# Hybrid block of state-space, delta-rule and convolution branches with gated projections

A Trainium2 kernel in Tile, and a series of changes to it. Each change is traced through the code, then its result is given.

The kernel normalises the tokens into `xh` and `xl`, a high and a low F32R part, and then runs a list of projection jobs (`run_jobs`) on PE woven with the mixing generators `dn_mix`, `sdg_mix` and `sd_mix`. The mixers and the jobs of `sc_jobs` leave the branch results in DRAM tiles: `opd` quarters for the delta-rule branch, `y_sd` and `rin_d` for the SSD branch, and `conv` for the short convolution. Generators such as `sums` and `right_x` are advanced one step at a time beside the main work, and build the operand sums that the second part needs. That part walks through `groups` of seven phases each, a seven-product block scheme for the gates, the branch projections and the output projection, with PSUM tiles `y` and `z` and SBUF slots shared by tag. Order comes from the dependences of tiles in SBUF, PSUM and DRAM as the code writes and reads them, so a reader must stand after its writer in the code.

## The inputs

The reference program's inputs, by name, type and shape:

~~~text
x: float32 [1, 1024, 1024]
meta_tokens: float32 [16, 1024]
norm_pre: float32 [1, 1024]
norm_post: float32 [1, 1024]
w_in: float32 [1, 1024, 13856]
ssd_conv_w: float32 [1, 4, 1536]
ssd_conv_b: float32 [1, 1536]
ssd_dt_bias: float32 [1, 16]
ssd_a_log: float32 [1, 16]
ssd_d: float32 [1, 16]
ssd_norm: float32 [1, 1024]
sc_conv_w: float32 [1, 3, 1024]
dn_conv_w: float32 [1, 4, 3072]
dn_dt_bias: float32 [1, 8]
dn_a_log: float32 [1, 8]
dn_norm: float32 [1, 128]
w_branch: float32 [1, 3, 1024, 1024]
w_out: float32 [1, 1024, 1024]
~~~

## The kernel

This version passes the check below. Parts that the changes do not touch are left out, as marked.

~~~python
from contextlib import ExitStack
import concourse.bass as bass
import concourse.tile as tile
from concourse import mybir
from concourse.masks import make_identity
from concourse._compat import with_exitstack
F32 = mybir.dt.float32
F32R = mybir.dt.float32r
F16 = mybir.dt.float16
AF = mybir.ActivationFunctionType
ALU = mybir.AluOpType
PSUM = bass.MemoryType.PSUM
DRAM = bass.MemoryType.DRAM
P = 128
D = 1024
KT = D // P
SEQ = 1024
META = 16
TK = META + SEQ
HALO = 4
XO, XW = 48, 1088
HALF = 512
EPS = 1e-6
NCH = 1 + SEQ // P
C_SZ, C_SX, C_SB, C_SC, C_DT = 0, 1024, 2048, 2304, 2560
C_CB, C_CC, C_CH, C_CG = 2576, 3600, 4624, 5648
C_Q, C_K, C_V, C_DZ = 6672, 7696, 8720, 9744
C_DB, C_DA, C_G = 10768, 10776, 10784
SSD_H, DN_H = 16, 8
NDEC = SSD_H + DN_H
NSM = NDEC + DN_H
LEVELS = 7
PS_DENSE, PS_MIX = 3, 4
ORDER = (2, 1, 0)
HK = KT // 2
GAPS = {"sm": 1.0, 8: 2.3, 7: 2.0, 6: 1.75, 5: 1.45, "s0": 2.0, "sd": 2.4, "sx": 2.0, "sg": 2.0, "sl": 2.6}
class Block:
    def __init__(self, i, l, n, t0, c0):
        self.i, self.l, self.n, self.t0, self.c0 = i, l, n, t0, c0
        self.w = l * n
        self.toks = slice(t0, t0 + l * n)
        self.outs = slice(t0 - META, t0 - META + l * n)
        self.chunks = slice(c0, c0 + n)
        self.levels = l.bit_length() - 1
    def tok(self, j):
        return slice(self.t0 + j * self.l, self.t0 + (j + 1) * self.l)
    def out(self, j):
        return slice(self.t0 - META + j * self.l, self.t0 - META + (j + 1) * self.l)
    def col(self, j):
        return slice(j * self.l, (j + 1) * self.l)
    def split(self, ap):
        return ap.rearrange("p (c f) -> p c f", c=self.n)
# ... lines 53 to 55 left out
BLOCKS = (B0, B1, B2)
BIG = (B1, B2)
def three(t0):
    n = TK - t0
    b = n // 6 * 2
    return [(t0, n - 2 * b), (t0 + n - 2 * b, b), (t0 + n - b, b)]
TWO = [(META, HALF), (META + HALF, HALF)]
# ... lines 63 to 68 left out
):
    nc = tc.nc
    V, A, GP, PE, DMA = nc.vector, nc.scalar, nc.gpsimd, nc.tensor, nc.sync
    w_in, w_branch, w_out = w_in[0], w_branch[0], w_out[0]
    x, out = x[0], out[0]
    def hand_pool(name, bufs=1, **kw):
        st = ExitStack()
        return st.enter_context(tc.tile_pool(name=name, bufs=bufs, reuse_waits="tile", **kw)), st
    pers = ctx.enter_context(tc.tile_pool(name="pers", bufs=1))
# ... lines 78 to 81 left out
    dram = ctx.enter_context(tc.tile_pool(name="dram", bufs=1, space=DRAM))
    def mt(name):
        return psm.tile([P, 512], F32, tag="m", name=name)
    y_sd = [dram.tile([P, SEQ], F32, name=f"y_sd{i}") for i in range(KT)]
    cum_d = dram.tile([NDEC, TK], F32, name="cum_d")
    OPS = ("11", "n21", "t2", "t3", "t1", "t4", "22")
    opd = {s: {o: dram.tile([P, HK, HALF], F32, name=f"{s}_{o}") for o in OPS}
           for s in ("x", "dn", "sc", "sd", "wo")}
    conv = {(i, j): dram.tile([P, HK, HALF], F32, name=f"conv{i}{j}") for i in range(2) for j in range(2)}
    def quarters(s, i, j):
        return [opd[s][n] for n in {(0, 0): ("11",), (0, 1): ("t1", "t3"), (1, 0): ("n21",), (1, 1): ("22",)}[i, j]]
    def background(eng, *args, **kw):
        tc.keep_in_program_order(eng.dma_start(*args, **kw))
    def sums(s, straight=None):
        o = dict(opd[s], **(straight or {}))
        for dst, a, b in (("t1", None, "11"), ("t3", None, "22"), ("t2", "t1", "22"), ("t4", "t2", "n21")):
            if a:
                background(GP, o[dst], o[a])
                yield 0
            background(GP, o[dst], o[b], accum_op=ALU.add, max_dma_last_dim=2048)
            yield 0
    rin_d = [dram.tile([1, SEQ], F32, name=f"rin_d{g}") for g in range(2)]
    ident = pers.tile([P, P], F32, name="ident")
    make_identity(nc, ident)
    eps = pers.tile([P, 1], F32, name="eps")
    V.memset(eps, EPS)
    warm = pers.tile([P, 1], F32, name="warm")
    A.activation(warm, eps, AF.Sqrt)
    snw = pers.tile([P, KT], F32, name="snw")
    nsnw = pers.tile([P, KT], F32, name="nsnw")
    xh, xl = (xp.tile([P, KT, XW], F32R, name=n, align_bytes=256)[:, :, XO:XO + TK] for n in ("xh", "xl"))
    jobs, raws, splits = [], {}, {}
    def load_raw(i):
        if i < len(jobs) and i not in raws:
            raw = wp.tile([P, KT, P], F32, tag="wraw", name=f"raw{i}")
            DMA.dma_start(raw, jobs[i][0].rearrange("(k p) f -> p k f", p=P))
            raws[i] = raw
    def split(i):
        if i < len(jobs) and i not in splits:
            load_raw(i)
            w = wp.tile([P, 2, KT, P], F32R, tag="w", name=f"w{i}")
            wh, wl = w[:, 0], w[:, 1]
            A.copy(wh, raws[i])
            V.tensor_tensor(wl, raws[i], wh.bitcast(F32), ALU.subtract)
            splits[i] = (wh, wl)
    def run_jobs(i0, i1):
        for i in range(i0, i1):
            split(i)
            load_raw(i + 1)
            w = splits.pop(i)
            for n, cost in enumerate(jobs[i][1](w)):
                if n == 10:
                    split(i + 1)
                    load_raw(i + 2)
                yield cost
    def dense(w, rh, rl, groups, use, m=P, name="d"):
        wh, wl = w
        for gi, (c0, n) in enumerate(groups):
            ps = psd.tile([P, 512], F32, tag="d", name=f"{name}{gi}")
# ... lines 141 to 149 left out
            yield 3 * n
    def weave(mix, n_dense, gap):
        i0 = weave.done
        weave.done = i0 + n_dense
# ... lines 154 to 168 left out
    gain = pool.tile([P, D], F32, name="gain", tag="sca", bufs=1)
    ntile = (TK + P - 1) // P
    def norm_load(i):
        n = min(P, TK - i * P)
        xt = pool.tile([P, D], F32, name=f"xt{i}", tag="tm", bufs=3)
        if i == 0:
            DMA.dma_start(xt[META:], x[0:P - META, :])
            DMA.dma_start(xt[:META], meta)
            GP.dma_start(gain, norm_pre.broadcast_to([P, D]))
        else:
            DMA.dma_start(xt[:n], x[i * P - META:i * P - META + n, :])
        return xt, n
    def norm_tile(i, xt, n):
        sq = pool.tile([P, D], F32, name=f"sq{i}", tag="zT", bufs=2)
        rs = pool.tile([P, 1], F32, name=f"rs{i}", tag="rs", bufs=3)
# ... lines 184 to 199 left out
    identh = cst.tile([P, P], F16, name="identh")
    tri = cst.tile([P, P], F32, name="tri")
    masks = cst.tile([P, LEVELS, P], F16, name="masks")
    cols = cst.tile([P, 256], F32, name="cols")
    dcol = cst.tile([P, KT], F32, name="dcol")
    cmean = cst.tile([P, P], F32, name="cmean")
    cmeanr = cst.tile([P, P], F32R, name="cmeanr")
    eps2 = cst.tile([P, 1], F32, name="eps2")
    ndnw = cst.tile([P, 1], F32, name="ndnw")
    def constants():
# ... lines 210 to 216 left out
        for n in range(LEVELS):
            m = 1 << n
            nb = P // (2 * m)
            mk0 = pool.tile([P, P], F32, tag="R", name=f"mk{n}", bufs=2)
# ... lines 221 to 230 left out
        rows0 = pool.tile([P, P], F32, tag="vn", name="rows0", bufs=2)
        rows1 = pool.tile([P, P], F32, tag="vn", name="rows1", bufs=2)
# ... lines 233 to 250 left out
    def dn_cw(k, t):
        c = k * 24 + t
        return cols[:, c:c + 1]
    def sc_cw(k, t):
        c = 96 + k * 8 + t
        return cols[:, c:c + 1]
    def sd_cw(k, t):
        c = 128 + k * 12 + t
        return cols[:, c:c + 1]
    def sd_cb(t):
        return cols[:, 176 + t:177 + t]
    dnw = cols[:, 196:197]
    dt_tm = cst.tile([P, NCH, SSD_H], F32, name="dt_tm")
    beta = cst.tile([P, NCH, DN_H], F32, name="beta")
    nbeta = cst.tile([P, NCH, DN_H], F32, name="nbeta")
    ncum = cst.tile([P, NCH, NDEC], F32, name="ncum")
    necum = cst.tile([P, NCH, NDEC], F32, name="necum")
    edec = cst.tile([P, NCH, NDEC], F32, name="edec")
    etot = cst.tile([P, NCH, NDEC], F32, name="etot")
    sm_parts = {}
    def scalars_load():
        wraw = pool.tile([P, KT, NSM], F32, name="smw", tag="AH128", bufs=2)
        for c0, o0, n in ((C_DT, 0, SSD_H), (C_DA, SSD_H, DN_H), (C_DB, NDEC, DN_H)):
            DMA.dma_start(wraw[:, :, o0:o0 + n], w_in[:, c0:c0 + n].rearrange("(k p) f -> p k f", p=P))
        bias = pool.tile([P, NSM], F32, name="smbias", tag="S", bufs=2)
# ... lines 276 to 278 left out
        alog = pool.tile([P, NDEC], F32, name="alog", tag="S", bufs=2)
        DMA.dma_start(alog[:, 0:SSD_H], ssd_a_log.broadcast_to([P, SSD_H]))
        DMA.dma_start(alog[:, SSD_H:NDEC], dn_a_log.broadcast_to([P, DN_H]))
        swa = pool.tile([P, KT, 2, NSM], F32R, name="swa", tag="XU128", bufs=2)
        swb = pool.tile([P, KT, 2, NSM], F32R, name="swb", tag="XU128", bufs=2)
# ... lines 284 to 287 left out
        sp = pool.tile([2 * NSM, TK], F32, name="sproj", tag="vT", bufs=1)
        add2 = pool.tile([2 * NSM, NSM], F32, name="add2", tag="vn", bufs=2)
        V.tensor_tensor(add2, ident[:2 * NSM, 0:NSM], ident[:2 * NSM, NSM:2 * NSM], ALU.add)
        sm_parts.update(bias=bias, alog=alog, sp=sp, add2=add2)
        def products():
            for gi, (c0, n) in enumerate(three(0)):
                o = psd.tile([P, 512], F32, tag="d", name=f"sm{gi}")[:2 * NSM, :n]
                for k in range(KT):
                    PE.matmul(o, lhsT=swa[:, k].rearrange("p a f -> p (a f)"), rhs=xh[:, k, c0:c0 + n],
                              start=k == 0, stop=False)
                    PE.matmul(o, lhsT=swb[:, k].rearrange("p a f -> p (a f)"), rhs=xl[:, k, c0:c0 + n],
                              start=False, stop=k == KT - 1)
                    if k < KT - 1:
                        yield 2 * n
                A.copy(sp[:, c0:c0 + n], o)
                yield 2 * n
        return products()
    def scalars():
        bias, alog, sp, add2 = (sm_parts[n] for n in ("bias", "alog", "sp", "add2"))
        def t(name, tag, dt=F32):
            return pool.tile([P, NCH, NDEC], dt, name=name, tag=tag + "128", bufs=2)
# ... lines 309 to 313 left out
        v = pool.tile([P, NCH, NSM], F32, name="smv", tag="F128", bufs=2)
# ... lines 315 to 322 left out
        ea = pool.tile([P, NDEC], F32, name="smea", tag="vn", bufs=2)
# ... lines 324 to 365 left out
    def big(name, tag, bufs, n=TK):
        return pool.tile([P, n], F32, name=name, tag=tag, bufs=bufs)
    def tmp(name, n=TK + HALO):
        return pool.tile([P, n], F32, name=name, tag="t", bufs=5)
    def tmaj(name):
        return pool.tile([P, NCH, P], F32, name=name, tag="tm", bufs=3)
    def sq_mat(b, name, tag, bufs, dt=F32):
        return pool.tile([b.l, b.n, b.l], dt, name=f"{name}_{b.i}", tag=f"{tag}{b.l}", bufs=bufs)
    def conv_job(cw, dst, t0, name, bias=None):
        def go(w):
            raw = tmp(name + "raw")
# ... lines 377 to 391 left out
        return go
    def act_job(dst, name, fn=AF.Silu):
        def go(w):
            yield from dense(w, xh, xl, TWO,
                             lambda o, c0, n: A.activation(dst[:, c0 - META:c0 - META + n], o, fn), name=name)
        return go
    def lazy(col, fn):
        jobs.append((w_in[:, col:col + P], fn))
    def cum_row(hd, name):
        r = tmp(name)
        DMA.dma_start(r[:, :TK], cum_d[hd:hd + 1, :].broadcast_to([P, TK]))
        return r
    def decay(row, hd, b, name):
        f = sq_mat(b, name, "F", 2)
        V.tensor_tensor(f, b.split(row[:b.l, b.toks]), ncum[:b.l, b.chunks, hd:hd + 1].broadcast_to([b.l, b.n, b.l]),
                        ALU.add)
        GP.affine_select(out=f, in_=f, pattern=[[0, b.n], [1, b.l]], compare_op=ALU.is_ge, fill=-30000.0, base=0,
                         channel_multiplier=-1)
        A.activation(f, f, AF.Exp)
        return f
    def to_tm(src, b, name, t0=0):
        ps = mt(f"{name}{b.i}")
        for j in range(b.n):
            tk = b.tok(j)
            PE.transpose(ps[:b.l, j * P:(j + 1) * P], src[:, tk.start - t0:tk.stop - t0], ident)
        return ps[:b.l, :b.n * P].rearrange("p (c f) -> p c f", f=P)
    def dn_jobs(h, tiles):
        n = f"dn{h}"
        def k(w):
            kq = tiles["kq"] = pool.tile([P, 2, TK], F32, name=n + "kq", tag="kq", bufs=2)
            tiles["k"], tiles["q"] = kq[:, 0, :], kq[:, 1, META:]
            yield from conv_job(lambda i: dn_cw(i, 8 + h), tiles["k"], 0, n + "k")(w)
        def q(w):
            yield from conv_job(lambda i: dn_cw(i, h), tiles["q"], META, n + "q")(w)
        def z(w):
            tiles["z"] = big(n + "z", "zT", 2, SEQ)
            yield from act_job(tiles["z"], n + "z")(w)
        def v(w):
            tiles["v"] = big(n + "v", "vT", 1)
            yield from conv_job(lambda i: dn_cw(i, 16 + h), tiles["v"], 0, n + "v")(w)
        lazy(C_K + h * P, k)
        lazy(C_Q + h * P, q)
        lazy(C_DZ + h * P, z)
        lazy(C_V + h * P, v)
    def dn_mix(h, tiles):
# ... lines 437 to 443 left out
        rn = pool.tile([P, NCH], F32, name=n + "rn", tag="rn", bufs=2)
# ... lines 445 to 471 left out
        PT, Y, AH, AL, XU = {}, {}, {}, {}, {}
        def idb(b):
            return identh[:b.l, None, :b.l].broadcast_to([b.l, b.n, b.l])
        for b in BLOCKS:
# ... lines 476 to 499 left out
            XU[b] = pool.tile([b.l, 2 * b.w + b.l], F16, name=f"{n}XU{b.i}", tag=f"XU{b.l}", bufs=2)
            yield 1500
        def U(b):
            return b.split(XU[b][:, 0:b.w])
        def X(b):
            return b.split(XU[b][:, b.w:2 * b.w])
        def parity(ap, m, odd):
            return ap.rearrange("p (q h i) -> p q h i", h=2, i=m)[:, :, odd, :]
        def both(b, m):
            pair = XU[b][:, 0:2 * (b.w + m)].rearrange("p (u r) -> p u r", u=2)[:, :, 0:b.w]
            return pair.rearrange("p u (q h i) -> p u q h i", h=2, i=m)[:, :, :, 0, :]
        def masked(b, lv):
            c = sq_mat(b, f"{n}C{lv}", "C", 4, F16)
            V.tensor_tensor(c, AH[b], masks[:b.l, lv:lv + 1, :b.l].broadcast_to([b.l, b.n, b.l]), ALU.mult)
            return c
        C = {b: masked(b, 0) for b in BLOCKS}
# ... lines 516 to 523 left out
        for lv in range(1, LEVELS):
            m = 1 << lv
            todo = [b for b in BLOCKS if lv < b.levels]
            Z = {}
# ... lines 528 to 554 left out
        E = {}
# ... lines 556 to 575 left out
        S = None
        tail = []
        for b in BLOCKS:
            po = None if b is B0 else psm.tile([P, 512], F32, tag="o", name=f"{n}o{b.i}", bufs=1)
            for j in range(b.n):
                c = b.c0 + j
                if S is None:
                    R = vtm[:b.l, c, :]
                else:
                    pks = mt(f"{n}ks{c}")
                    PE.matmul(pks[:b.l, :P], lhsT=kT[:, b.tok(j)], rhs=S, start=True, stop=True)
                    R = pool.tile([P, P], F32, name=f"{n}R{c}", tag="R", bufs=2)
# ... lines 588 to 591 left out
                vn = pool.tile([P, P], F32, name=f"{n}vn{c}", tag="vn", bufs=2)
# ... lines 593 to 595 left out
                if c < NCH - 1:
                    psu = mt(f"{n}su{c}")
                    PE.matmul(psu[:, :P], lhsT=kd[:b.l, c, :], rhs=vn[:b.l], start=True, stop=True)
                    Sn = pool.tile([P, P], F32, name=f"{n}S{c}", tag="S", bufs=2)
# ... lines 600 to 607 left out
                S = Sn
# ... lines 609 to 611 left out
            osq = pool.tile([P, HALF], F32, name=f"{n}osq{b.i}", tag="An128", bufs=2)
            A.activation(osq, po, AF.Square)
            GP.tensor_tensor(osq, osq, qT[:, b.outs], ALU.add)
            oh = pool.tile([P, HALF], F32R, name=f"{n}oh{b.i}", tag="PT128", bufs=2)
            A.copy(oh, osq)
            ol = pool.tile([P, HALF], F32R, name=f"{n}ol{b.i}", tag="ol", bufs=2)
            GP.tensor_tensor(ol, osq, oh.bitcast(F32), ALU.subtract)
            V.scalar_tensor_tensor(zT[:, b.outs], po, dnw if h // HK == b.i - 1 else ndnw, zT[:, b.outs],
                                   ALU.mult, ALU.mult)
            tail.append((b, osq, oh, ol))
        yield 4500
        for b, osq, oh, ol in tail:
            pm = mt(f"{n}ms{b.i}")
            PE.matmul(pm, lhsT=cmeanr, rhs=oh, start=True, stop=False)
            PE.matmul(pm, lhsT=cmeanr, rhs=ol, start=False, stop=True)
            A.activation(osq, pm, AF.Sqrt, bias=eps2)
            V.reciprocal(osq, osq)
            V.tensor_tensor(zT[:, b.outs], zT[:, b.outs], osq, ALU.mult)
            yield 1500
        for j in range(2):
            for dst in quarters("dn", h // HK, j):
                DMA.dma_start(dst[:, h % HK, :], zT[:, j * HALF:(j + 1) * HALF])
    def sc_jobs(t):
        n = f"sc{t}"
        tl = {}
        h0 = META - 2
        def c(w):
            tl["c"] = tmp(n + "c")
            yield from dense(w, xh, xl, three(h0), lambda o, c0, m: A.copy(tl["c"][:, c0:c0 + m], o), name=n + "c")
        def hh(w):
            ch = tl["c"]
            yield from dense(w, xh, xl, three(h0),
                             lambda o, c0, m: V.tensor_tensor(ch[:, c0:c0 + m], o, ch[:, c0:c0 + m], ALU.mult),
                             name=n + "h")
            acc = tl["a"] = big(n + "a", "sca", 1, SEQ)
            V.tensor_scalar(acc, ch[:, h0:h0 + SEQ], sc_cw(0, t), None, ALU.mult)
            for k in range(1, 3):
                V.scalar_tensor_tensor(acc, ch[:, h0 + k:h0 + k + SEQ], sc_cw(k, t), acc, ALU.mult, ALU.add)
            for j in range(2):
                (GP if t == KT - 1 else DMA).dma_start(conv[t // HK, j][:, t % HK, :], acc[:, j * HALF:(j + 1) * HALF])
        return (C_CC + t * P, c), (C_CH + t * P, hh)
    pairs = {}
    def pair(i):
        if i not in pairs:
            pairs[i] = pool.tile([P, 2, TK], F32, name=f"pair{i}", tag="kq", bufs=2)
        return pairs[i]
    def sdg_jobs(g, grp):
        n = f"sg{g}"
        def bj(w):
            grp["B"] = big(n + "B", "vT", 1)
            yield from conv_job(lambda i: sd_cw(i, 8 + g), grp["B"], 0, n + "B", sd_cb(8 + g))(w)
        def cj(w):
            grp["C"] = pair(g)[:, 0, :]
            yield from conv_job(lambda i: sd_cw(i, 10 + g), grp["C"], META, n + "C", sd_cb(10 + g))(w)
        lazy(C_SB + g * P, bj)
        lazy(C_SC + g * P, cj)
    def sd_jobs(t, tiles):
        n = f"sd{t}"
        def xj(w):
            tiles["x"] = pair(t % 2)[:, 1, :]
            yield from conv_job(lambda i: sd_cw(i, t), tiles["x"], 0, n + "x", sd_cb(t))(w)
        def zj(w):
            tiles["z"] = big(n + "z", "zT", 2, SEQ)
            tiles["r"] = [cum_row(2 * t + a, f"{n}r{a}") for a in range(2)]
            yield from act_job(tiles["z"], n + "z")(w)
        lazy(C_SX + t * P, xj)
        lazy(C_SZ + t * P, zj)
    def sdg_mix(g, grp):
        n = f"sg{g}"
        BT, CT = grp["B"], grp["C"]
        Btm = grp["Btm"] = tmaj(n + "Btm")
        cb = grp["cb"] = {}
        for b in BLOCKS:
            pb = to_tm(BT, b, n + "pb")
            A.copy(Btm[:b.l, b.chunks, :], pb)
            yield 1000
            if b is B0:
                continue
            pc = mt(f"{n}cb{b.i}")
            for j in range(b.n):
                PE.matmul(pc[:, b.col(j)], lhsT=BT[:, b.tok(j)], rhs=CT[:, b.out(j)], start=True, stop=True)
            cb[b] = sq_mat(b, n + "cb", "An", 2)
            A.copy(cb[b], b.split(pc))
            yield 750
    def sd_mix(t, grp, tiles):
# ... lines 697 to 700 left out
        if t % 4 == 0:
            grp["sqa"] = {b: pool.tile([P, b.w], F32, name=f"sqa{t}_{b.i}", tag="Y128", bufs=2) for b in BIG}
# ... lines 703 to 706 left out
        def per_head(src, b):
            return src[:b.l, b.chunks, h0:h0 + 2].unsqueeze(3).broadcast_to([b.l, b.n, 2, 64])
        def heads(ap):
            return ap.rearrange("p c (a b) -> p c a b", a=2)
        H = {b: pool.tile([P, b.n, P], F32, name=f"{n}H{b.i}", tag="XU128", bufs=2) for b in BIG}
        for b in BLOCKS:
# ... lines 713 to 735 left out
            if b is not B0:
                G = []
                for a in range(2):
                    f = decay(rows[a], h0 + a, b, f"{n}F{a}")
                    A.activation(ec[a * 64:(a + 1) * 64, b.outs], rows[a][a * 64:(a + 1) * 64, b.toks], AF.Exp)
                    V.tensor_tensor(f, f, cb[b], ALU.mult)
                    G.append(f)
                    yield 2600
                po = psm.tile([P, 512], F32, tag="o", name=f"{n}o{b.i}", bufs=1)
                for j in range(b.n):
                    PE.matmul(po[:, b.col(j)], lhsT=H[b][:, j, :], rhs=CT[:, b.out(j)], start=True, stop=True)
            if b is B0:
                continue
            pdg = mt(f"{n}dg{b.i}")
            for j in range(b.n):
                for a in range(2):
                    sl = slice(a * 64, (a + 1) * 64)
                    PE.matmul(pdg[sl, b.col(j)], lhsT=xd[:, b.c0 + j, sl], rhs=G[a][:, j, :], start=True, stop=True)
            V.tensor_tensor(ec[:, b.outs], po, ec[:, b.outs], ALU.mult)
            V.scalar_tensor_tensor(xT[:, b.toks], xT[:, b.toks], dcol[:, t:t + 1], pdg, ALU.mult, ALU.add)
            V.tensor_tensor(xT[:, b.toks], xT[:, b.toks], ec[:, b.outs], ALU.add)
            V.tensor_tensor(zT[:, b.outs], xT[:, b.toks], zT[:, b.outs], ALU.mult)
            yield 600
        A.dma_start(y_sd[t], zT)
        for b in BIG:
            if t % 4 == 0:
                A.activation(sqa[b], zT[:, b.outs], AF.Square)
            else:
                sq = pool.tile([P, b.w], F32, name=f"{n}sq{b.i}", tag="PT128", bufs=2)
                A.activation(sq, zT[:, b.outs], AF.Square)
                V.tensor_tensor(sqa[b], sqa[b], sq, ALU.add)
        if t % 4 == 3:
            yield 3000
            for b in BIG:
                ps = mt(f"{n}ms{b.i}")
                sh = pool.tile([P, b.w], F32R, name=f"{n}sh{b.i}", tag="PT128", bufs=2)
                A.copy(sh, sqa[b])
                sl = pool.tile([P, b.w], F32R, name=f"{n}sl{b.i}", tag="ol", bufs=2)
                V.tensor_tensor(sl, sqa[b], sh.bitcast(F32), ALU.subtract)
                PE.matmul(ps, lhsT=cmeanr, rhs=sh, start=True, stop=False)
                PE.matmul(ps, lhsT=cmeanr, rhs=sl, start=False, stop=True)
                A.activation(sqa[b], ps, AF.Sqrt, bias=eps, scale=P / 512)
                V.reciprocal(sqa[b][0:1, :], sqa[b][0:1, :])
                A.dma_start(rin_d[t // 4][:, b.outs], sqa[b][0:1, :])
    def right_x():
        for i in range(2):
            for j in range(2):
                ts = slice(META + j * HALF, META + (j + 1) * HALF)
                for u in range(2):
                    ks = slice(i * HK + 2 * u, i * HK + 2 * u + 2)
                    t = tmp(f"xr{i}{j}{u}")[:, :SEQ].rearrange("p (k t) -> p k t", k=2)
                    h, l = xh[:, ks, ts].bitcast(F32), xl[:, ks, ts].bitcast(F32)
                    if i == j:
                        V.tensor_tensor(t, h, l, ALU.add)
                    else:
                        V.scalar_tensor_tensor(t, h, -1.0, l, ALU.mult, ALU.subtract)
                    for dst in quarters("x", i, j):
                        background(A, dst[:, 2 * u:2 * u + 2, :], t)
                    yield 0
    def turns(*gens):
        gens = list(gens)
        while gens:
            for g in list(gens):
                if next(g, None) is None:
                    gens.remove(g)
                else:
                    yield 0
    wo_straight = {n: w_out[i * HALF:(i + 1) * HALF, i * HALF:(i + 1) * HALF].rearrange("(k p) f -> p k f", p=P)
                   for i, n in enumerate(("11", "22"))}
    def right_wo():
        for i in range(2):
            for u in range(2):
                rows = w_out[(i * HK + 2 * u) * P:(i * HK + 2 * u + 2) * P, (1 - i) * HALF:(2 - i) * HALF]
                t = tmp(f"won{i}{u}")[:, :SEQ].rearrange("p (k t) -> p k t", k=2)
                background(DMA, t, rows.rearrange("(k p) f -> p k f", p=P))
                yield 0
                A.mul(t, t, -1.0)
                for dst in quarters("wo", i, 1 - i):
                    background(A, dst[:, 2 * u:2 * u + 2, :], t)
                yield 0
    dnt = [{} for _ in range(DN_H)]
    sdt = [{} for _ in range(KT)]
    grps = [{}, {}]
    plan = []
    def slot(kind, mix, *fns):
        n0 = len(jobs)
        for f in fns:
            f()
        plan.append((kind, mix, len(jobs) - n0))
    def chain(*gens):
        for g in gens:
            yield from g()
    sc = iter([f for t in range(KT) for f in sc_jobs(t)])
    def sc_next(n):
        for _ in range(n):
            lazy(*next(sc))
    def beside(main, side, every):
        for n, want in enumerate(main()):
            yield want
            if n % every == every - 1:
                next(side, None)
    pause = lambda n: (0 for _ in range(n))
    early = (lambda: (yield from chain(right_x, lambda: turns(sums("x"), right_wo()),
                                       lambda: turns(sums("wo", wo_straight), pause(6)))))()
    late = sums("dn")
    slot("dn", None, lambda: dn_jobs(0, dnt[0]))
    for h, n in enumerate((2, 2, 2, 2, 2, 2, 1, 1)):
        fs = [lambda h=h: dn_jobs(h + 1, dnt[h + 1])] if h < DN_H - 1 else [
            lambda: sdg_jobs(0, grps[0]), lambda: sd_jobs(0, sdt[0])]
        slot(4 + n, lambda h=h: beside(lambda: dn_mix(h, dnt[h]), early, 9), *fs, lambda n=n: sc_next(n))
    for t in range(KT):
        g = t // 4
        gens = ([lambda g=g: sdg_mix(g, grps[g])] if t % 4 == 0 else []) + [
            lambda t=t, g=g: sd_mix(t, grps[g], sdt[t])]
        mix = lambda gens=gens: beside(lambda: chain(*gens), late, 9)
        fs = []
        if t == 3:
            fs.append(lambda: sdg_jobs(1, grps[1]))
        fs.append((lambda t=t: sd_jobs(t + 1, sdt[t + 1])) if t < KT - 1 else lambda: sc_next(2))
        kind = {0: "s0", 3: "sx", 4: "sg", KT - 1: "sl"}.get(t, "sd")
        slot(kind, mix, *fs)
    tiles0 = [norm_load(i) for i in range(3)]
    smd = scalars_load()
    load_raw(0)
    first = run_jobs(0, 1)
    def take(gen, n):
        for _ in range(n):
            next(gen, None)
    for i in range(ntile):
        norm_tile(i, *tiles0[i])
        if i + 3 < ntile:
            tiles0.append(norm_load(i + 3))
        if i in (2, 5, 8):
            take(smd, KT)
            take(first, KT)
        if i == 7:
            constants()
# ... lines 873 to 875 left out
    plan[0] = ("sm", scalars(), plan[0][2] - 1)
    for kind, mix, n in plan:
        weave(mix() if callable(mix) else mix, n, GAPS[kind])
    wk_st.close()
    cst_st.close()
# ... lines 881 to 883 left out
    c1 = ctx.enter_context(tc.tile_pool(name="c1", bufs=1, reuse_waits="tile"))
    psc = ctx.enter_context(tc.tile_pool(name="psc", bufs=2, space=PSUM, reuse_waits="tile"))
    c2 = []
    PAIRS = 4
    SUB, ADD = ALU.subtract, ALU.add
    def block(tag):
        return c1.tile([P, HK, HALF], F32, name=tag + "_", tag=tag)
    spare = {}
    def ring(tag, shape, dt, bufs=4):
        spare[tag] = [c1.tile(list(shape), dt, name=f"{tag}_{n}", tag=tag, bufs=bufs) for n in range(bufs)]
    def take_tile(tag, shape, dt, name, bufs=4):
        return spare[tag].pop(0) if spare.get(tag) else c1.tile(list(shape), dt, name=name, tag=tag, bufs=bufs)
    def bank(tag):
        return psc.tile([P, 2, HALF], F32, tag=tag, name="p" + tag)
    def cols_of(src, c0=0):
        def load(t, i, j):
            DMA.dma_start(t, src[i * HALF:(i + 1) * HALF, c0 + j * HALF:c0 + (j + 1) * HALF].rearrange(
                "(k p) f -> p k f", p=P))
        return load
    groups = []
    merged, gate = {}, {}
    class Group:
        def __init__(self, kind, b):
            self.n, self.kind, self.b = len(groups), kind, b
            self.blk, self.raw, self.t, self.w, self.ps, self.st = {}, {}, {}, {}, {}, {}
            self.wsrc = {"g": cols_of(w_in, C_G + b * D), "b": cols_of(w_branch[b]), "cg": cols_of(w_in, C_CG),
                         "cb": cols_of(w_in, C_CB)}.get(kind)
            self.ops = opd[("sd", "sc", "dn")[b] if kind == "b" else "x"]
            if kind == "o":
                self.ops = dict(opd["wo"], **wo_straight)
        def load(self, *tags):
            for tag in tags:
                i, j = int(tag[1]) - 1, int(tag[2]) - 1
                if self.kind == "o":
                    self.blk[tag] = merged[j, i]
                else:
                    if self.n or tag not in self.blk:
                        self.blk[tag] = block(tag)
                    self.wsrc(self.blk[tag], j, i)
    POST = ("cg", "cb")
    for b in ORDER:
        for kind in "gb":
            groups.append(Group(kind, b))
        if b == ORDER[0]:
            for kind in POST:
                groups.append(Group(kind, 0))
    groups.append(Group("o", 0))
    last = len(groups) - 1
    def wk(t, u):
        return t[:, :, u * 256:(u + 1) * 256]
    NEG = (1, 4, 5)
    BANK = "yzyyzyz"
    LEFT = ("a11", "a12", "s2", "a21", "a11", "a22", "a12")
    def from_stream(g, ph):
        return g.n == 0 and ph < 2
    def t_load(g, ph):
        if from_stream(g, ph):
            return
        for u in range(2):
            t = g.raw[ph, u] = take_tile("tr", (P, 2, HALF), F32, f"tr{g.n}_{ph}{u}")
            DMA.dma_start(t, g.ops[OPS[ph]][:, 2 * u:2 * u + 2, :])
    def t_prep(g, ph, u):
        if from_stream(g, ph):
            ks, ts = slice(ph * HK + 2 * u, ph * HK + 2 * u + 2), slice(META, META + HALF)
            g.t[ph, u] = xh[:, ks, ts], xl[:, ks, ts]
            return
        h = take_tile("th", (P, 2, HALF), F32R, f"th{g.n}_{ph}{u}")
        l = c1.tile([P, 2, HALF], F32R, name=f"tl{g.n}_{ph}{u}", tag="tl", bufs=4)
        src = g.raw.pop((ph, u))
        A.copy(h, src)
        V.tensor_tensor(l, src, h.bitcast(F32), SUB)
        g.t[ph, u] = h, l
    def w_prep(g, ph, u):
        k = g.blk
        if ph == 2:
            if u == 0 and g.n:
                k["s2"] = block("s2")
            V.tensor_tensor(wk(k["s2"], u), wk(k["a22"], u), wk(k["a21"], u), SUB)
        src = wk(k[LEFT[ph]], u)
        w = c1.tile([P, 2, HK, 256], F32R, name=f"w{g.n}_{ph}{u}", tag="w", bufs=3)
        if ph in NEG and not from_stream(g, ph):
            A.mul(w[:, 0], src, -1.0)
            V.scalar_tensor_tensor(w[:, 1], src, -1.0, w[:, 0].bitcast(F32), ALU.mult, SUB)
        else:
            A.copy(w[:, 0], src)
            V.tensor_tensor(w[:, 1], src, w[:, 0].bitcast(F32), SUB)
        g.w[ph, u] = w
    def left_sum(g, dst, x, y, op):
        k = g.blk
        for u in range(2):
            V.tensor_tensor(wk(k[dst], u), wk(k[x], u), wk(k[y], u), op)
    def product(g, ph, q):
        u = q // 2
        fresh = ph in (0, 4) or (g.n, ph) == (0, 1)
        if fresh and q % 2 == 0:
            g.ps[BANK[ph], u] = bank(BANK[ph])
        o = g.ps[BANK[ph], u][:, q % 2, :]
        w = g.w[ph, u]
        cs = slice((q % 2) * P, (q % 2 + 1) * P)
        for k in range(HK):
            th, tl = g.t[ph, k // 2]
            r1, r2 = th[:, k % 2, :], tl[:, k % 2, :]
            PE.matmul(o, lhsT=w[:, 0, k, cs], rhs=r1, start=fresh and k == 0, stop=False, skip_group_check=not fresh)
            PE.matmul(o, lhsT=w[:, 0, k, cs], rhs=r2, start=False, stop=False, skip_group_check=not fresh)
            PE.matmul(o, lhsT=w[:, 1, k, cs], rhs=r1, start=False, stop=k == HK - 1, skip_group_check=not fresh)
    def passing(g, ph, u):
        if ph == 0 and g.n:
            g.ps["z", u] = bank("z")
            A.copy(g.ps["z", u], g.ps["y", u])
        elif ph in (0, 2, 3):
            t = g.st[ph, u] = c1.tile([P, 2, HALF], F32, tag=f"u{ph or 3}", name=f"u{ph}_{g.n}{u}", bufs=2)
            A.copy(t, g.ps["y", u])
    def quarter_tile(store, name, i, j):
        if (i, j) not in store:
            store[i, j] = c2[0].tile([P, HK, HALF], F32, name=f"{name}{i}{j}", tag=f"{name}{i}{j}")
        return store[i, j]
# ... lines 1000 to 1034 left out
    def out_setup():
        fin["gpost"] = c1.tile([P, D], F32, name="gpost", tag="gpost", bufs=2)
        DMA.dma_start(fin["gpost"], norm_post.broadcast_to([P, D]))
        fin["ss"] = c1.tile([P, SEQ // P, 4], F32, name="oss", tag="oss")
        fin["junk"] = c1.tile([P, HALF], F32, name="ojunk", tag="rin")
    def residual(tag, t0):
        xr = block(tag).rearrange("p k f -> p (k f)")
        for v in range(2):
            t = t0 + v
            fin["x", t] = xr[:, v * D:(v + 1) * D]
            DMA.dma_start(fin["x", t], x[t * P:(t + 1) * P, :])
    def out_piece(i, j, q, src, dst):
        t = i * PAIRS + q
        ss = fin["ss"][:, t, :]
        A.activation(fin["junk"], src, AF.Square, accum_out=ss[:, j:j + 1])
        V.tensor_tensor(dst, src, fin["gpost"][:, j * HALF:(j + 1) * HALF], ALU.mult)
        fin["o", t, j] = dst
        if ("o", t, 1 - j) not in fin:
            return
        tot = ss[:, 2:3]
        V.tensor_tensor(tot, ss[:, 0:1], ss[:, 1:2], ADD)
        A.activation(tot, tot, AF.Sqrt, bias=eps, scale=1.0 / D)
        V.reciprocal(tot, tot)
        for jj in (1 - j, j):
            es = slice(jj * HALF, (jj + 1) * HALF)
            o = fin["o", t, jj]
            V.scalar_tensor_tensor(o, o, tot, fin["x", t][:, es], ALU.mult, ADD)
            (DMA if jj else A).dma_start(out[t * P:(t + 1) * P, es], o)
    def scale_tasks():
        todo = []
        def close():
            i, j, u, t, r = todo.pop(0)
            n = i * HK + 2 * u
            for k in range(2):
                w = (snw if i == j else nsnw)[:, n + k:n + k + 1]
                V.scalar_tensor_tensor(t[:, k, :], t[:, k, :], w, r, ALU.mult, ALU.mult)
            for dst in quarters("sd", i, j):
                background(GP, dst[:, 2 * u:2 * u + 2, :], t)
        for i in range(2):
            for j in range(2):
                js = slice(j * HALF, (j + 1) * HALF)
                for u in range(2):
                    if todo:
                        close()
                    if u == 0:
                        r = take_tile("rin", (P, HALF), F32, f"rin{i}{j}", 1)
                        DMA.dma_start(r, rin_d[i][:, js].broadcast_to([P, HALF]))
                    t = c1.tile([P, 2, HALF], F32, name=f"ys{i}{j}{u}", tag="gpost", bufs=2)
                    for k in range(2):
                        background(GP, t[:, k, :], y_sd[i * HK + 2 * u + k][:, js])
                    todo.append((i, j, u, t, r))
                    yield 0
                    yield 0
        close()
    scale, sd_sums, sc_sums = scale_tasks(), sums("sd"), sums("sc")
    tick = c1.tile([P, 1], F32, name="tick", tag="tick")
    sc0 = 7 * (2 + len(POST))
    def extra(n, q):
        if q == 2 and 8 <= n < 25:
            next(scale, None)
        side = sc_sums if n in range(sc0 + 1, sc0 + 7) else sd_sums if n in range(sc0 + 8, sc0 + 20, 2) else None
        if q == 3 and side is not None:
            h = groups[n // 7].t[n % 7, 0][0]
            tc.keep_in_program_order(GP.tensor_copy(tick, h[:, 0, 0:1].bitcast(F32)))
            next(side, None)
    PARKED = {0: (0, 0), 3: (1, 1), 4: (1, 0), 5: (0, 1)}
    g0 = groups[0]
    with tc.high_priority(offset=400):
        g0.load("a11")
    for tag in ("a22", "a12", "a21"):
        g0.blk[tag] = block(tag)
    ring("tr", (P, 2, HALF), F32)
    ring("rin", (P, HALF), F32, 1)
    g0.blk["s2"] = block("s2")
    ring("th", (P, 2, HALF), F32R)
    with tc.high_priority(offset=400):
        for u in range(2):
            t_prep(g0, 0, u)
# ... lines 1113 to 1115 left out
    for n, (g, ph) in enumerate(steps):
# ... lines 1117 to 1122 left out
        if (g.n, ph) == (0, 2):
            xp_st.close()
            c2.append(ctx.enter_context(tc.tile_pool(name="c2", bufs=1, side="right", reuse_waits="tile")))
        if g.kind == POST[0] and ph in PARKED:
            ij = PARKED[ph]
            gate.pop(ij, None)
            DMA.dma_start(quarter_tile(gate, "gt", *ij), conv[ij])
        if g.kind == "o":
            if ph == 0:
# ... lines 1132 to 1166 left out
_INS = ["x", "meta_tokens", "norm_pre", "norm_post", "w_in", "ssd_conv_w", "ssd_conv_b", "ssd_dt_bias", "ssd_a_log",
        "ssd_d", "ssd_norm", "sc_conv_w", "dn_conv_w", "dn_dt_bias", "dn_a_log", "dn_norm", "w_branch", "w_out"]
_OUTS = [((1, 1024, 1024), "float32")]
def kernel(**inputs):
# ... lines 1171 to 1177 left out
    for name in _INS:
        a = _np.ascontiguousarray(inputs[name])
        arrays[f"in_{name}_dram"] = a
        args.append(nc.dram_tensor(f"in_{name}_dram", a.shape, _mybir.dt.from_np(a.dtype), kind="ExternalInput").ap())
    for i, (shape, dtype) in enumerate(_OUTS):
        dt = _mybir.dt.from_np(_np.dtype(dtype))
        args.append(nc.dram_tensor(f"out_{i}_dram", shape, dt, kind="ExternalOutput").ap())
# ... lines 1185 to 1190 left out
~~~

## The check

Each version is built for the chip and then run in the instruction-level simulator with its race detector on. The run must end, and the outputs must be finite and agree with the reference within bounds. A version can fail by a data race (a PSUM bank conflict among them), a semaphore race, a deadlock, NaN or inf, wrong values, a read of memory that it has not written, or a refusal by the build. The simulator fills memory that was never written with NaN and refuses most reads of bytes that still belong to an earlier tile. Tile gives a tile its slot at its first write; tiles of one tag take their slots in the order in which the code first writes them, while other ready work may be reordered; a deadlock over slots is found when the kernel is built.

## Change 1, to the kernel above

~~~diff
--- before.py
+++ after.py
@@ -647,9 +647,13 @@
             V.tensor_scalar(acc, ch[:, h0:h0 + SEQ], sc_cw(0, t), None, ALU.mult)
             for k in range(1, 3):
                 V.scalar_tensor_tensor(acc, ch[:, h0 + k:h0 + k + SEQ], sc_cw(k, t), acc, ALU.mult, ALU.add)
+        def g(w):
+            gs = tmp(n + "g")
+            yield from act_job(gs, n + "g")(w)
+            V.tensor_tensor(tl["a"], tl["a"], gs[:, :SEQ], ALU.mult)
             for j in range(2):
-                (GP if t == KT - 1 else DMA).dma_start(conv[t // HK, j][:, t % HK, :], acc[:, j * HALF:(j + 1) * HALF])
-        return (C_CC + t * P, c), (C_CH + t * P, hh)
+                (GP if t == KT - 1 else DMA).dma_start(conv[t // HK, j][:, t % HK, :], tl["a"][:, j * HALF:(j + 1) * HALF])
+        return (C_CC + t * P, c), (C_CH + t * P, hh), (C_CG + t * P, g)
     pairs = {}
     def pair(i):
         if i not in pairs:
@@ -839,7 +843,7 @@
                                        lambda: turns(sums("wo", wo_straight), pause(6)))))()
     late = sums("dn")
     slot("dn", None, lambda: dn_jobs(0, dnt[0]))
-    for h, n in enumerate((2, 2, 2, 2, 2, 2, 1, 1)):
+    for h, n in enumerate((3, 3, 2, 3, 2, 3, 2, 3)):
         fs = [lambda h=h: dn_jobs(h + 1, dnt[h + 1])] if h < DN_H - 1 else [
             lambda: sdg_jobs(0, grps[0]), lambda: sd_jobs(0, sdt[0])]
         slot(4 + n, lambda h=h: beside(lambda: dn_mix(h, dnt[h]), early, 9), *fs, lambda n=n: sc_next(n))
@@ -851,7 +855,7 @@
         fs = []
         if t == 3:
             fs.append(lambda: sdg_jobs(1, grps[1]))
-        fs.append((lambda t=t: sd_jobs(t + 1, sdt[t + 1])) if t < KT - 1 else lambda: sc_next(2))
+        fs.append((lambda t=t: sd_jobs(t + 1, sdt[t + 1])) if t < KT - 1 else lambda: sc_next(3))
         kind = {0: "s0", 3: "sx", 4: "sg", KT - 1: "sl"}.get(t, "sd")
         slot(kind, mix, *fs)
     tiles0 = [norm_load(i) for i in range(3)]
@@ -920,7 +924,7 @@
                     if self.n or tag not in self.blk:
                         self.blk[tag] = block(tag)
                     self.wsrc(self.blk[tag], j, i)
-    POST = ("cg", "cb")
+    POST = ("cb",)
     for b in ORDER:
         for kind in "gb":
             groups.append(Group(kind, b))
~~~

The change moves the `C_CG` gate into a third job of each `sc_jobs` entry, raises the `sc_next` counts and drops the "cg" group from `POST`. Two things are to be checked: whether the `sc_next` counts together draw all twenty-four jobs, and whether the steps derived from `sc0` and `POST[0]` still load `conv` and run `sc_sums` and `sd_sums` before their readers.

Eight entries of three jobs make 24. The counts 3, 3, 2, 3, 2, 3, 2, 3 add up to 21, and `sc_next(3)` draws the other three. `run_jobs` takes them in list order, so each g multiplies its `tl["a"]` and stores slice `t % HK` before the hh of the next `t` writes the single `sca` slot. All four `conv` tiles are complete when `plan` ends.

The groups are now g, b, "cb", g, b, g, b, "o", of seven phases each. `POST[0]` is "cb", so `conv` is loaded at steps 14, 17, 18 and 19, and the gate enters only through the job g.

`sc0` is 7 × 3 = 21. `sums` has 1 + 1 + 2 + 2 = 6 yields. `sc_sums` gets steps 22 to 27, and the group that reads "sc" starts at 28. `scale` gets steps 8 to 24, 17 advances for 16 yields and the last `close()`. `sd_sums` then gets 29, 31, up to 39, six advances, and the "sd" group starts at 42. Each writer stands before its reader.

Verdict: it passes the check.

Result: the version passed the check.

## Change 2, on top of change 1

This one passes the check and is taken as given; some later changes start from it.

~~~diff
--- before.py
+++ after.py
@@ -770,17 +770,16 @@
                 V.tensor_tensor(sqa[b], sqa[b], sq, ALU.add)
         if t % 4 == 3:
             yield 3000
+            ps = mt(f"{n}ms")
             for b in BIG:
-                ps = mt(f"{n}ms{b.i}")
-                sh = pool.tile([P, b.w], F32R, name=f"{n}sh{b.i}", tag="PT128", bufs=2)
-                A.copy(sh, sqa[b])
-                sl = pool.tile([P, b.w], F32R, name=f"{n}sl{b.i}", tag="ol", bufs=2)
-                V.tensor_tensor(sl, sqa[b], sh.bitcast(F32), ALU.subtract)
-                PE.matmul(ps, lhsT=cmeanr, rhs=sh, start=True, stop=False)
-                PE.matmul(ps, lhsT=cmeanr, rhs=sl, start=False, stop=True)
-                A.activation(sqa[b], ps, AF.Sqrt, bias=eps, scale=P / 512)
-                V.reciprocal(sqa[b][0:1, :], sqa[b][0:1, :])
-                A.dma_start(rin_d[t // 4][:, b.outs], sqa[b][0:1, :])
+                for j in range(b.n):
+                    c = b.c0 - 1 + j
+                    PE.matmul(ps[:, 2 * c:2 * c + 2], lhsT=sqa[b][:, b.col(j)], rhs=cmean[:, 0:2], start=True, stop=True)
+            r = pool.tile([P, SEQ // P], F32, name=f"{n}r", tag="rn", bufs=2)
+            A.activation(r, ps[:, :2 * SEQ // P].rearrange("p (c a) -> p c a", a=2)[:, :, 0], AF.Sqrt, bias=eps, scale=P / 512)
+            V.reciprocal(r, r)
+            with nc.allow_non_contiguous_dma(reason="a factor a token"):
+                A.dma_start(rin_d[t // 4].rearrange("o (c p) -> p (o c)", p=P), r)
     def right_x():
         for i in range(2):
             for j in range(2):
@@ -817,6 +816,23 @@
                 for dst in quarters("wo", i, 1 - i):
                     background(A, dst[:, 2 * u:2 * u + 2, :], t)
                 yield 0
+    def scale_first():
+        for j in range(2):
+            js = slice(j * HALF, (j + 1) * HALF)
+            r = pool.tile([P, HALF], F32, name=f"rin0{j}", tag="vT", bufs=1)
+            background(GP, r, rin_d[0][:, js].broadcast_to([P, HALF]))
+            for u in range(2):
+                t = tmp(f"ys0{j}{u}")[:, :SEQ].rearrange("p (k t) -> p k t", k=2)
+                for k in range(2):
+                    background(GP, t[:, k, :], y_sd[2 * u + k][:, js])
+                yield 0
+                yield 0
+                for k in range(2):
+                    w = (snw if j == 0 else nsnw)[:, 2 * u + k:2 * u + k + 1]
+                    V.scalar_tensor_tensor(t[:, k, :], t[:, k, :], w, r, ALU.mult, ALU.mult)
+                for dst in quarters("sd", 0, j):
+                    background(GP, dst[:, 2 * u:2 * u + 2, :], t)
+                yield 0
     dnt = [{} for _ in range(DN_H)]
     sdt = [{} for _ in range(KT)]
     grps = [{}, {}]
@@ -841,7 +857,7 @@
     pause = lambda n: (0 for _ in range(n))
     early = (lambda: (yield from chain(right_x, lambda: turns(sums("x"), right_wo()),
                                        lambda: turns(sums("wo", wo_straight), pause(6)))))()
-    late = sums("dn")
+    late, later = sums("dn"), scale_first()
     slot("dn", None, lambda: dn_jobs(0, dnt[0]))
     for h, n in enumerate((3, 3, 2, 3, 2, 3, 2, 3)):
         fs = [lambda h=h: dn_jobs(h + 1, dnt[h + 1])] if h < DN_H - 1 else [
@@ -851,7 +867,7 @@
         g = t // 4
         gens = ([lambda g=g: sdg_mix(g, grps[g])] if t % 4 == 0 else []) + [
             lambda t=t, g=g: sd_mix(t, grps[g], sdt[t])]
-        mix = lambda gens=gens: beside(lambda: chain(*gens), late, 9)
+        mix = lambda gens=gens, t=t: beside(lambda: chain(*gens), late if t < 4 else later, 4 if t < 4 else 3)
         fs = []
         if t == 3:
             fs.append(lambda: sdg_jobs(1, grps[1]))
@@ -951,7 +967,7 @@
             ks, ts = slice(ph * HK + 2 * u, ph * HK + 2 * u + 2), slice(META, META + HALF)
             g.t[ph, u] = xh[:, ks, ts], xl[:, ks, ts]
             return
-        h = take_tile("th", (P, 2, HALF), F32R, f"th{g.n}_{ph}{u}")
+        h = c1.tile([P, 2, HALF], F32R, name=f"th{g.n}_{ph}{u}", tag="th", bufs=4)
         l = c1.tile([P, 2, HALF], F32R, name=f"tl{g.n}_{ph}{u}", tag="tl", bufs=4)
         src = g.raw.pop((ph, u))
         A.copy(h, src)
@@ -964,7 +980,7 @@
                 k["s2"] = block("s2")
             V.tensor_tensor(wk(k["s2"], u), wk(k["a22"], u), wk(k["a21"], u), SUB)
         src = wk(k[LEFT[ph]], u)
-        w = c1.tile([P, 2, HK, 256], F32R, name=f"w{g.n}_{ph}{u}", tag="w", bufs=3)
+        w = take_tile("w", (P, 2, HK, 256), F32R, f"w{g.n}_{ph}{u}", 3)
         if ph in NEG and not from_stream(g, ph):
             A.mul(w[:, 0], src, -1.0)
             V.scalar_tensor_tensor(w[:, 1], src, -1.0, w[:, 0].bitcast(F32), ALU.mult, SUB)
@@ -1074,7 +1090,7 @@
                 V.scalar_tensor_tensor(t[:, k, :], t[:, k, :], w, r, ALU.mult, ALU.mult)
             for dst in quarters("sd", i, j):
                 background(GP, dst[:, 2 * u:2 * u + 2, :], t)
-        for i in range(2):
+        for i in (1,):
             for j in range(2):
                 js = slice(j * HALF, (j + 1) * HALF)
                 for u in range(2):
@@ -1094,7 +1110,7 @@
     tick = c1.tile([P, 1], F32, name="tick", tag="tick")
     sc0 = 7 * (2 + len(POST))
     def extra(n, q):
-        if q == 2 and 8 <= n < 25:
+        if q == 2 and 9 <= n < 18:
             next(scale, None)
         side = sc_sums if n in range(sc0 + 1, sc0 + 7) else sd_sums if n in range(sc0 + 8, sc0 + 20, 2) else None
         if q == 3 and side is not None:
@@ -1109,8 +1125,8 @@
         g0.blk[tag] = block(tag)
     ring("tr", (P, 2, HALF), F32)
     ring("rin", (P, HALF), F32, 1)
+    ring("w", (P, 2, HK, 256), F32R, 3)
     g0.blk["s2"] = block("s2")
-    ring("th", (P, 2, HALF), F32R)
     with tc.high_priority(offset=400):
         for u in range(2):
             t_prep(g0, 0, u)
~~~

## Change 3, to the kernel above

~~~diff
--- before.py
+++ after.py
@@ -766,17 +766,16 @@
                 V.tensor_tensor(sqa[b], sqa[b], sq, ALU.add)
         if t % 4 == 3:
             yield 3000
+            ps = mt(f"{n}ms")
             for b in BIG:
-                ps = mt(f"{n}ms{b.i}")
-                sh = pool.tile([P, b.w], F32R, name=f"{n}sh{b.i}", tag="PT128", bufs=2)
-                A.copy(sh, sqa[b])
-                sl = pool.tile([P, b.w], F32R, name=f"{n}sl{b.i}", tag="ol", bufs=2)
-                V.tensor_tensor(sl, sqa[b], sh.bitcast(F32), ALU.subtract)
-                PE.matmul(ps, lhsT=cmeanr, rhs=sh, start=True, stop=False)
-                PE.matmul(ps, lhsT=cmeanr, rhs=sl, start=False, stop=True)
-                A.activation(sqa[b], ps, AF.Sqrt, bias=eps, scale=P / 512)
-                V.reciprocal(sqa[b][0:1, :], sqa[b][0:1, :])
-                A.dma_start(rin_d[t // 4][:, b.outs], sqa[b][0:1, :])
+                for j in range(b.n):
+                    c = b.c0 - 1 + j
+                    PE.matmul(ps[:, 2 * c:2 * c + 2], lhsT=sqa[b][:, b.col(j)], rhs=cmean[:, 0:2], start=True, stop=True)
+            r = pool.tile([P, SEQ // P], F32, name=f"{n}r", tag="rn", bufs=2)
+            A.activation(r, ps[:, :2 * SEQ // P].rearrange("p (c a) -> p c a", a=2)[:, :, 0], AF.Sqrt, bias=eps, scale=P / 512)
+            V.reciprocal(r, r)
+            with nc.allow_non_contiguous_dma(reason="a factor a token"):
+                A.dma_start(rin_d[t // 4].rearrange("o (c p) -> p (o c)", p=P), r)
     def right_x():
         for i in range(2):
             for j in range(2):
~~~

The change computes the SSD norm factors with fp32 matmuls that put tokens on partitions, and stores them to `rin_d` through one strided DMA for each group of four. Two things are to be checked: whether the two-column matmuls with `start=True` into one bank `ps` leave each other's results intact, and whether the rearranged `rin_d` write puts each factor at its own token.

`ps` is one [P, 512] F32 tile, which is one bank. The eight token chunks of `BIG` give c = 0 to 7, and matmul c writes columns 2c and 2c + 1, so no two write the same column. Each has `start=True, stop=True` and sums its 128 channels in one matmul. The Trainium skill's PSUM page states that such a start clears written-bits over the whole bank but leaves the data of columns it does not write. No later matmul accumulates there, so all eight results stand when `A.activation` reads column 2c of each pair.

`lhsT=sqa[b][:, b.col(j)]` is the stationary operand, so its token columns become output partitions. `ps[p, 2c]`, and after it `r[p, c]`, belongs to token 128c + p. The pattern `"o (c p) -> p (o c)"` with `p=P` sends element [p, c] to position 128c + p of the [1, SEQ] tile. The 128 × 8 elements name each of the 1024 positions once, and `scale_tasks` reads `rin_d[i][:, js]` by token position.

Verdict: it passes the check.

Result: the version passed the check.

## Change 4, on top of change 1

~~~diff
--- before.py
+++ after.py
@@ -924,7 +924,7 @@
                     if self.n or tag not in self.blk:
                         self.blk[tag] = block(tag)
                     self.wsrc(self.blk[tag], j, i)
-    POST = ("cb",)
+    POST = ("cg", "cb")
     for b in ORDER:
         for kind in "gb":
             groups.append(Group(kind, b))
~~~

The change puts the "cg" group back into `POST`, while the third job of each `sc_jobs` entry still multiplies by the silu of the `C_CG` projection before `conv` is stored. Two things are to be checked: whether the `C_CG` gate enters the merged result exactly once, and whether the steps counted from the larger `sc0` still run `sc_sums` and `sd_sums` before their readers.

In the version it starts from, g computes the silu of the `C_CG` projection, multiplies `tl["a"]` by it and stores the product in `conv`. This diff leaves that job alone and puts `Group("cg", 0)` back. Its `wsrc` is `cols_of(w_in, C_CG)` and its operands are `opd["x"]`, so it projects the same tokens by the same columns. As `POST[0]` it also loads the `conv` quarters into `gate` at phases 0, 3, 4 and 5. In the kernel at the top `sc_jobs` projects only `C_CC` and `C_CH`, and this group is where the gate enters. Here `conv` arrives already gated, so the gate is applied twice.

The steps hold. `sc0` is 7 × 4 = 28. `sc_sums` takes its six steps at 29 to 34, before the "sc" group at 35. `scale` ends at 24, and `sd_sums` takes 36, 38, up to 46, before the "sd" group at 49.

Every buffer is written and ordered, so the values stay finite, but the convolution branch carries one factor too many and the output is wrong.

Verdict: it gives wrong values.

Result: the version gave wrong values.

~~~text
output 0 (1, 1024, 1024): relative error 7.199e-02 (under 2e-2 is asked for); farthest at (0, 905, 726): 0.7321465015411377 for 4.963973045349121
~~~

## Change 5, on top of change 2

~~~diff
--- before.py
+++ after.py
@@ -1110,7 +1110,7 @@
     tick = c1.tile([P, 1], F32, name="tick", tag="tick")
     sc0 = 7 * (2 + len(POST))
     def extra(n, q):
-        if q == 2 and 9 <= n < 18:
+        if q == 2 and 8 <= n < 25:
             next(scale, None)
         side = sc_sums if n in range(sc0 + 1, sc0 + 7) else sd_sums if n in range(sc0 + 8, sc0 + 20, 2) else None
         if q == 3 and side is not None:
@@ -1125,8 +1125,8 @@
         g0.blk[tag] = block(tag)
     ring("tr", (P, 2, HALF), F32)
     ring("rin", (P, HALF), F32, 1)
-    ring("w", (P, 2, HK, 256), F32R, 3)
     g0.blk["s2"] = block("s2")
+    ring("th", (P, 2, HALF), F32R)
     with tc.high_priority(offset=400):
         for u in range(2):
             t_prep(g0, 0, u)
~~~

The change widens the `scale` window in `extra` to steps 8 through 24, removes `ring("w", ...)` and creates a `th` ring that `t_prep` does not draw from. Two things are to be checked: whether the `th` ring tiles that are never written keep no slot from the tiles of `t_prep`, and whether `take_tile` gives `w_prep` usable `w` tiles without a ring.

`ring("th", (P, 2, HALF), F32R)` puts four tiles in `spare["th"]`. `t_prep` builds `h` by `c1.tile(..., tag="th", bufs=4)` and pops none of them. They are never written, and a slot is given at the first write, so all four slots stay with `t_prep`. Two `h` tiles a phase make four slots enough for two phases. The products and the `tick` copy that free a pair read only their own phase's `g.t` and `g.w`, so they never need the pair that waits.

Without the ring `spare.get("w")` is None, and `take_tile` runs `c1.tile(list(shape), dt, name=name, tag=tag, bufs=bufs)` with `bufs` 3. Each `w_prep` gets a new tile on three slots.

The window gives 17 advances, at steps 8 to 24. `for i in (1,)` has four passes of two yields, so the ninth advance, at step 16, runs the last `close()`, and the eight after it find the generator finished and return None. `y_sd` and `rin_d` were written during `plan`. `sc0` is 21, so `sd_sums` starts at 29, after the last `close()`.

Verdict: it passes the check.

Result: the version passed the check.

## Change 6, on top of change 2

~~~diff
--- before.py
+++ after.py
@@ -647,13 +647,9 @@
             V.tensor_scalar(acc, ch[:, h0:h0 + SEQ], sc_cw(0, t), None, ALU.mult)
             for k in range(1, 3):
                 V.scalar_tensor_tensor(acc, ch[:, h0 + k:h0 + k + SEQ], sc_cw(k, t), acc, ALU.mult, ALU.add)
-        def g(w):
-            gs = tmp(n + "g")
-            yield from act_job(gs, n + "g")(w)
-            V.tensor_tensor(tl["a"], tl["a"], gs[:, :SEQ], ALU.mult)
             for j in range(2):
-                (GP if t == KT - 1 else DMA).dma_start(conv[t // HK, j][:, t % HK, :], tl["a"][:, j * HALF:(j + 1) * HALF])
-        return (C_CC + t * P, c), (C_CH + t * P, hh), (C_CG + t * P, g)
+                (GP if t == KT - 1 else DMA).dma_start(conv[t // HK, j][:, t % HK, :], acc[:, j * HALF:(j + 1) * HALF])
+        return (C_CC + t * P, c), (C_CH + t * P, hh)
     pairs = {}
     def pair(i):
         if i not in pairs:
@@ -859,7 +855,7 @@
                                        lambda: turns(sums("wo", wo_straight), pause(6)))))()
     late, later = sums("dn"), scale_first()
     slot("dn", None, lambda: dn_jobs(0, dnt[0]))
-    for h, n in enumerate((3, 3, 2, 3, 2, 3, 2, 3)):
+    for h, n in enumerate((2, 2, 2, 2, 2, 2, 1, 1)):
         fs = [lambda h=h: dn_jobs(h + 1, dnt[h + 1])] if h < DN_H - 1 else [
             lambda: sdg_jobs(0, grps[0]), lambda: sd_jobs(0, sdt[0])]
         slot(4 + n, lambda h=h: beside(lambda: dn_mix(h, dnt[h]), early, 9), *fs, lambda n=n: sc_next(n))
@@ -871,7 +867,7 @@
         fs = []
         if t == 3:
             fs.append(lambda: sdg_jobs(1, grps[1]))
-        fs.append((lambda t=t: sd_jobs(t + 1, sdt[t + 1])) if t < KT - 1 else lambda: sc_next(3))
+        fs.append((lambda t=t: sd_jobs(t + 1, sdt[t + 1])) if t < KT - 1 else lambda: sc_next(2))
         kind = {0: "s0", 3: "sx", 4: "sg", KT - 1: "sl"}.get(t, "sd")
         slot(kind, mix, *fs)
     tiles0 = [norm_load(i) for i in range(3)]
@@ -940,7 +936,7 @@
                     if self.n or tag not in self.blk:
                         self.blk[tag] = block(tag)
                     self.wsrc(self.blk[tag], j, i)
-    POST = ("cb",)
+    POST = ("cg", "cb")
     for b in ORDER:
         for kind in "gb":
             groups.append(Group(kind, b))
~~~

The change removes the `C_CG` gate job from `sc_jobs`, lowers the `sc_next` counts and restores the "cg" group in `POST`, keeping `scale_first` and the `w` ring. Two things are to be checked: whether the `sc_next` counts draw all sixteen remaining jobs so that `conv` is complete, and whether the `scale` window in `extra` finishes before `sd_sums` under the larger `sc0`.

`sc_jobs` returns two pairs again, so `sc` holds 16 jobs. The counts 2, 2, 2, 2, 2, 2, 1, 1 add up to 14, and `sc_next(2)` draws the last two. Each hh stores its own `acc` to slice `t % HK` of both halves, so eight hh jobs fill every slice of the four `conv` tiles. The "cg" group, steps 14 to 20, loads them at steps 14, 17, 18 and 19. The gate enters only through that group, because no job projects `C_CG` any more.

`sc0` is 7 × 4 = 28. `scale_tasks` with `for i in (1,)` has four passes of two yields and a last `close()`, which is nine advances. The window `9 <= n < 18` gives exactly nine, and the last `close()` runs at step 17. `sd_sums` gets 36, 38, up to 46, six advances for the six yields of `sums`, and the group that reads "sd" starts at 49. `sc_sums` gets 29 to 34, before the "sc" group at 35. Each sum follows its quarters and precedes its reader.

Verdict: it passes the check.

Result: the version passed the check.
